# A change to a kernel

A Trainium2 kernel in Tile. Each change is traced through the code before it is run; then its result is given, and at the end why.

## The inputs

From the reference program:

~~~python
D_MODEL = 1024
BATCH = 1
SEQ = 256
DEPTH = 2
EPS = 1e-6
HEAD_DIM = 64
ATTN_PATTERNS = ((128, 1), (512, 4), (2048, 16))
N_ATTN_GROUPS = 3
HEADS_PER_GROUP = 8
N_ATTN_HEADS = N_ATTN_GROUPS * HEADS_PER_GROUP
ATTN_WIDTH = N_ATTN_HEADS * HEAD_DIM
ATTN_OUT_WIDTH = HEADS_PER_GROUP * HEAD_DIM
ROPE_THETA = 10000.0
SSD_WIDTH = 2 * D_MODEL
SSD_HEAD_DIM = 64
SSD_HEADS = SSD_WIDTH // SSD_HEAD_DIM
SSD_GROUPS = 8
SSD_HEADS_PER_GROUP = SSD_HEADS // SSD_GROUPS
SSD_STATE = 128
SSD_CHUNK = 128
SSD_CONV = 4
SSD_XBC_WIDTH = SSD_WIDTH + 2 * SSD_GROUPS * SSD_STATE
LRU_BLOCKS = 16
LRU_BLOCK_WIDTH = 80
LRU_WIDTH = LRU_BLOCKS * LRU_BLOCK_WIDTH
LRU_CONV = 4
LRU_C = 8.0
N_BRANCHES = 3
IN_SPLITS = (ATTN_WIDTH, ATTN_WIDTH, ATTN_WIDTH, SSD_WIDTH, SSD_XBC_WIDTH, SSD_HEADS,
             LRU_WIDTH, LRU_WIDTH, N_BRANCHES * D_MODEL)
IN_COLS = sum(IN_SPLITS)
MOE_GROUPS = 4
EXPERTS_PER_GROUP = 8
N_EXPERTS = MOE_GROUPS * EXPERTS_PER_GROUP
TOP_K = 2
~~~

The reference program's inputs, by name, type and shape:

~~~text
x: float32 [1, 256, 1024]
c: float32 [1, 1024]
positions: int32 [1, 256]
ada_w: float32 [2, 1024, 6144]
ada_b: float32 [2, 6144]
norm1_g: float32 [2, 1024]
norm2_g: float32 [2, 1024]
w_in: float32 [2, 1024, 16416]
ssd_conv_w: float32 [2, 4, 4096]
ssd_conv_b: float32 [2, 4096]
ssd_dt_bias: float32 [2, 32]
ssd_a_log: float32 [2, 32]
ssd_d: float32 [2, 32]
ssd_norm_g: float32 [2, 2048]
lru_conv_w: float32 [2, 4, 1280]
lru_conv_b: float32 [2, 1280]
lru_w_r: float32 [2, 16, 80, 80]
lru_b_r: float32 [2, 1280]
lru_w_i: float32 [2, 16, 80, 80]
lru_b_i: float32 [2, 1280]
lru_lambda: float32 [2, 1280]
w_br_attn: float32 [2, 512, 1024]
w_br_ssd: float32 [2, 2048, 1024]
w_br_lru: float32 [2, 1280, 1024]
w_out: float32 [2, 1024, 1024]
router_wg: float32 [2, 1024, 4]
router_bg: float32 [2, 4]
router_we: float32 [2, 1024, 4, 8]
router_be: float32 [2, 4, 8]
exp_w_gate: float32 [2, 32, 1024, 512]
exp_w_up: float32 [2, 32, 1024, 512]
exp_w_down: float32 [2, 32, 512, 1024]
final_g: float32 [1024]
~~~

## The kernel

This version passes the check below. Parts that the changes do not touch are left out, as marked.

~~~python
import math
from collections import deque
from contextlib import ExitStack, nullcontext
import numpy as np
import concourse.bass as bass
import concourse.tile as tile
from concourse import mybir
F32 = mybir.dt.float32
F32R = mybir.dt.float32r
I32 = mybir.dt.int32
AF = mybir.ActivationFunctionType
OP = mybir.AluOpType
AX = mybir.AxisListType
DEPTH = 2
EPS = 1e-6
NEG = -1e30
CAP = 64
N_PAGES, N_HALF = 42, 11
DENSE, BRANCH, OUT, MOE = (4, 8), (99, 9), (99, 4), (99, 0)
IF_AT, MOE_IF, MOE_CLAIM, MOE_LAST = 8, 6, 7, 3
LEAD, OUT_LEAD = 4, 3
Q0, K0, V0, Z0, X0, DT0, LG0, LX0, MG0 = 0, 1536, 3072, 4608, 6656, 10752, 10784, 12064, 13344
def _chunks():
    ch = []
    def put(kind, i, c0, n=512):
        ch.append((kind, i, [(c0, c0 + n)]))
# ... lines 27 to 51 left out
CHUNKS = _chunks()
CHUNK_W = [sum(hi - lo for lo, hi in pieces) for _, _, pieces in CHUNKS]
CHUNK_AT = [1024 * sum(CHUNK_W[:i]) for i in range(len(CHUNKS) + 1)]
def _straddles(i):
    return 0 < i < 10 and (128 * i) % 80 != 0
LRU_B = [0]
for _i in range(10):
    LRU_B.append(LRU_B[-1] + (4 if _straddles(_i) else 2))
_COLS = {}
# ... lines 61 to 65 left out
NCOL = _nc
MODC = _COLS["cw"][0]
_CONST = {}
# ... lines 69 to 71 left out
    def put(name, a):
        off = sum(p.shape[1] for p in parts)
        _CONST[name] = (off, off + a.shape[1])
        parts.append(np.ascontiguousarray(a, dtype=np.float32))
# ... lines 76 to 93 left out
CONSTS = _consts()
EARLY = _CONST["mask"][0]
def bc(ap, shape):
    return ap.to_broadcast(shape)
class Pages:
    def __init__(self, pool, n):
        self.pool, self.n, self.live, self.on_free = pool, n, 0, None
    def get(self, shape, dtype, name):
        assert self.live < self.n, name
        self.live += 1
        return self.pool.tile(shape, dtype, name=name, tag="page")
    def free(self, n=1):
        self.live -= n
        if self.on_free:
            self.on_free()
class Ring:
    def __init__(self, nc, pages, loads):
        self.nc, self.pages, self.loads = nc, pages, deque(loads)
        self.ready = deque()
        self.reserve = 0
        self.ahead = 8
        pages.on_free = self.pump
        self.on = False
    def start(self):
        self.on = True
        self.pump()
    def pump(self):
        while self.on and self.loads and len(self.ready) < self.ahead and self.pages.live < self.pages.n - self.reserve:
            self.issue()
    def issue(self):
        shape, src = self.loads.popleft()
        t = self.pages.get(shape, F32, "w")
        self.last = self.nc.sync.dma_start(t, src).ins
        self.ready.append(t)
    def take(self):
        if not self.ready:
            self.issue()
        t = self.ready.popleft()
        self.pump()
        return t
class Side:
    def __init__(self):
        self.clock, self.threads = 0, []
    def add(self, gen):
        self.threads.append([self.clock, gen])
    def tick(self, most=3):
        self.clock += 1
        n = 0
        for t in list(self.threads):
            if n >= most:
                break
            if t[0] <= self.clock:
                n += 1
                try:
                    t[0] = self.clock + next(t[1])
                except StopIteration:
                    self.threads.remove(t)
    def drain(self, keep=0):
        while len(self.threads) > keep:
            self.tick(99)
def trunk(tc, a, out):
    nc = tc.nc
    ctx = ExitStack()
    with ctx:
        cpool = ctx.enter_context(tc.tile_pool(name="const", bufs=1))
        small = ctx.enter_context(tc.tile_pool(name="small", bufs=1))
        ppool = ctx.enter_context(tc.tile_pool(name="pages", bufs=N_PAGES))
        psum = ctx.enter_context(tc.tile_pool(name="ps", bufs=1, space=bass.MemoryType.PSUM))
        Trunk(tc, nc, a, out, cpool, small, ppool, psum).run()
class Trunk:
    def __init__(self, tc, nc, a, out, cpool, small, ppool, psum):
        self.tc, self.nc, self.a, self.out = tc, nc, a, out
        self.cpool, self.small, self.psum = cpool, small, psum
        self.pages = Pages(ppool, N_PAGES)
        self.side = Side()
        self.table_op = None
    def const(self, name):
        lo, hi = _CONST[name]
        return self.cn[:, lo:hi]
    def col(self, l, name):
        lo, hi = _COLS[name]
        if lo < MODC:
            return self.modc[:, l, lo:hi]
        assert l == self.cols_of
        return self.cols[:, lo - MODC:hi - MODC]
    def k(self, shape, name, bufs=2, dtype=F32):
        return self.small.tile(shape, dtype, name=name, tag=name, bufs=bufs)
    def half(self, shape, name, dtype=F32):
        return self.small.tile(shape, dtype, name=name, tag="half", bufs=N_HALF)
    def warm(self, f, after):
        t = self.k([128, 1], "warm", 1)
        self.act(t, after, f, scale=0.0)
    def pm(self):
        t = self.psum.tile([128, 512], F32, name="pm", tag="pm", bufs=4)
        return t
    def ps(self):
        t = self.psum.tile([128, 512], F32, name="pside", tag="pside", bufs=4)
        return t
    def after(self, ins):
        return self.tc.issue_after(ins) if ins else nullcontext()
    def mm(self, o, l, r, start=True, stop=True):
        return self.nc.tensor.matmul(o, l, r, start=start, stop=stop, skip_group_check=True)
    def mm3(self, o, lh, ll, rh, rl, start, stop):
        self.mm(o, lh, rh, start, False)
        self.mm(o, lh, rl, False, False)
        self.mm(o, ll, rh, False, stop)
    def tr(self, o, i):
        self.nc.tensor.transpose(o, i, self.ident)
    def act(self, o, i, f, chain=False, **kw):
        if not chain and f in (AF.Copy, AF.Identity, AF.Square):
            self.nc.scalar.activation(out=o, in_=i, func=f, **kw)
            return
        with self.after(self.table_op):
            self.table_op = self.nc.scalar.activation(out=o, in_=i, func=f, **kw).ins
    def copy(self, o, i):
        self.nc.scalar.activation(out=o, in_=i, func=AF.Copy)
    def tt(self, o, x, y, op):
        self.nc.vector.tensor_tensor(out=o, in0=x, in1=y, op=op)
    def ts(self, o, x, s1, op0, s2=None, op1=None):
        if op1 is None:
            self.nc.vector.tensor_scalar(o, x, s1, None, op0=op0)
        else:
            self.nc.vector.tensor_scalar(o, x, s1, s2, op0=op0, op1=op1)
    def stt(self, o, x, s, y, op0, op1):
        self.nc.vector.scalar_tensor_tensor(out=o, in0=x, scalar=s, in1=y, op0=op0, op1=op1)
    def rmax(self, o, x):
        self.nc.vector.tensor_reduce(out=o, in_=x, axis=AX.X, op=OP.max)
    def rsum(self, o, x):
        self.nc.vector.tensor_reduce(out=o, in_=x, axis=AX.X, op=OP.add)
    def split_act(self, hi, lo, src):
        self.copy(hi, src)
        self.tt(lo, src, hi.bitcast(F32), OP.subtract)
    def run(self):
        nc, a = self.nc, self.a
        self.cn = self.cpool.tile([128, CONSTS.shape[1]], F32, name="cn")
        self.modc = self.cpool.tile([128, DEPTH, MODC], F32, name="modc")
        self.x = [self.pages.get([128, 1024], F32, f"x{b}") for b in range(2)]
        cT = self.cpool.tile([128, 8], F32, name="cT")
        pos = self.cpool.tile([128, 2], I32, name="pos")
        nc.scalar.dma_start(cT, a["c"])
        for b in range(2):
            nc.scalar.dma_start(self.x[b], a["x"][b * 128:(b + 1) * 128])
        nc.scalar.dma_start(self.modc, a["modc"])
        nc.scalar.dma_start(self.cn[:, 0:EARLY], a["consts"][:, 0:EARLY])
        nc.gpsimd.dma_start(pos, a["positions"])
        self.load_cols(0)
        self.ident = self.const("ident")
        self.eps = self.cpool.tile([128, 1], F32, name="eps")
        nc.vector.memset(self.eps, EPS)
        self.ler = self.cpool.tile([128, 128], F32R, name="ler")
        self.oner = self.cpool.tile([128, 1], F32R, name="oner")
        self.gtr = self.cpool.tile([128, 128], F32R, name="gtr")
        self.acol = [self.cpool.tile([128, 32], F32, name=f"acol{l}") for l in range(DEPTH)]
        ca = self.k([128, 8], "ca", 1)
        self.act(ca, cT, AF.Silu)
        self.c32 = self.cpool.tile([128, 8, 32], F32, name="c32")
        self.ca = ca
        jobs = self.jobs = [self.layer_jobs(l) for l in range(DEPTH)]
        loads = []
        for l in range(DEPTH):
            for phase in jobs[l]:
                loads += [j.loads[q] for j, q in phase if q is not None]
            loads += self.expert_loads(l)
        self.ring = Ring(nc, self.pages, loads)
        self.dense_claim()
        self.ring.reserve, self.ring.ahead = 6, 99
        self.ring.start()
        with self.after(self.ring.last):
            nc.sync.dma_start(self.cn[:, EARLY:], a["consts"][:, EARLY:])
        self.pos_in = pos
        for l in range(DEPTH):
            self.layer(l, jobs[l])
        self.final()
    def load_cols(self, l):
        self.cols = self.k([128, NCOL - MODC], "cols", 1)
        self.rows = self.k([128, 100], "rows", 1)
        self.nc.gpsimd.dma_start(self.cols, self.a["cols"][l])
        self.nc.gpsimd.dma_start(self.rows, self.a["rows"][l])
        self.cols_of = l
    def rope_tables(self, pos):
        nc = self.nc
        pf = self.k([128, 2], "pf", 1)
        nc.vector.tensor_copy(pf, pos)
        self.cos = self.cpool.tile([128, 2, 32], F32, name="cos")
        self.sin = self.cpool.tile([128, 2, 32], F32, name="sin")
        self.nsin = self.cpool.tile([128, 2, 32], F32, name="nsin")
        t = self.half([128, 2, 2, 32], "ang")
        ang, kk = t[:, 0], t[:, 1]
        for b in range(2):
            self.ts(ang[:, b], self.const("freq"), pf[:, b:b + 1], OP.mult)
        big = 12582912.0
        self.ts(kk, ang, 1.0 / (2 * math.pi), OP.mult, big, OP.add)
        self.ts(kk, kk, big, OP.subtract)
        c1 = 6.28125
        c2 = 0.0019350051879882812
        c3 = 2 * math.pi - c1 - c2
        for c in (c1, c2, c3):
            self.stt(ang, kk, -c, ang, OP.mult, OP.add)
        self.ts(ang, ang, math.pi - 1e-6, OP.min, -(math.pi - 1e-6), OP.max)
        self.act(self.sin, ang, AF.Sin)
        self.stt(kk, ang, -1.0, ang, OP.mult, OP.max)
        self.ts(kk, kk, -1.0, OP.mult, math.pi / 2, OP.add)
        self.act(self.cos, kk, AF.Sin)
        self.ts(self.nsin, self.sin, -1.0, OP.mult)
    def ada_job(self, l, n, kind, i):
        return Job(self, "ada", [([128, 2, 512], self.a["ada_w"][l, n, q]) for q in range(4)], (l, n, kind, i))
    def gate_page(self, l, i):
        g = self.gate[l, i] = self.pages.get([128, 1024], F32, "gate")
        src = self.a["ada_b"][l:l + 1, (2 + 3 * i) * 1024:(3 + 3 * i) * 1024]
        self.nc.gpsimd.dma_start(g, bass.AP(tensor=src.tensor, offset=src.offset, ap=[[0, 128], [1, 1024]]))
    def spread(self, p, row, start=True):
        self.mm(p, self.const("le")[0:1], row, start, True)
    def ada_finish(self, job):
        l, n, kind, i = job.arg
        co = self.half([128, 512], "cond")
        p = job.banks[0] if kind == "c" and l == self.l == 0 and i < 16 else self.ps()
        if kind == "g":
            self.copy(co, job.banks[0])
# ... lines 312 to 314 left out
            o = g[:, (i % 2) * 512:(i % 2) * 512 + 512]
            self.mm(p, bc(self.const("sel"), [128, 128]), co)
            self.tt(o, p, o, OP.add)
            return
        self.nc.vector.transpose(out=co, in_=job.banks[0])
        for b in range(4):
            self.mm(p[32 * b:32 * b + 32, 0:4], self.const("fold"), co.rearrange("p (t b r) -> p b t r", t=4, b=4)[:, b, :, 0])
        o = self.acol[l][:, i:i + 4]
        bias = {0: "bsc1", 8: "bsh1", 16: "bsc2", 24: "bsh2"}[i - i % 8]
        b = self.col(l, bias)[:, i % 8:i % 8 + 4]
        self.tt(o, p[:, 0:4], b, OP.add)
        if i < 8 or 16 <= i < 24:
            g = self.col(l, "n1" if i < 8 else "n2")[:, i % 8:i % 8 + 4]
            self.stt(o, o, 1.0, g, OP.add, OP.mult)
    def rstd(self, o, ss, n):
        self.act(o, ss, AF.Sqrt, scale=1.0 / n, bias=self.eps)
        self.nc.vector.reciprocal(o, o)
    def square(self, b, n, ss, junk):
        self.act(junk, self.x[b][:, 512 * n:512 * n + 512], AF.Square, accum_out=ss[:, n:n + 1])
        if n == 0:
            self.ts(ss[:, 0:1], ss[:, 0:1], 1.0 / 1024, OP.mult, EPS, OP.add)
    def rms(self, ss):
        r = self.k([128, 1], "rs", 4)
        self.act(r, ss[:, 1:2], AF.Sqrt, scale=1.0 / 1024, bias=ss[:, 0:1])
        self.nc.vector.reciprocal(r, r)
        return r
    def norm(self, b, junk):
        ss = self.k([128, 2], "ss", 4)
        for n in range(2):
            self.square(b, n, ss, junk[:, 512 * n:512 * n + 512])
        return self.rms(ss)
    def dense_claim(self):
        self.hT, self.hh, self.hl = [[self.pages.get([128, 4, 256], d, n) for h in range(2)]
                                     for n, d in (("hT", F32), ("hh", F32R), ("hl", F32R))]
    def dense_norm(self, l):
        self.dg = []
        for b in range(2):
            d = self.half([128, 128], "dg")
            self.ts(d, self.ident, self.norm(b, self.hh[b].rearrange("p k t -> p (k t)")), OP.mult)
            self.dg.append(d)
    def dense_x(self, h):
        for kp in (2 * h, 2 * h + 1):
            p = self.ps().rearrange("p (k t) -> p k t", k=2)
            for k in range(2):
                kc = 2 * kp + k
                for b in range(2):
                    self.mm(p[:, k, b * 128:(b + 1) * 128], self.x[b][:, kc * 128:(kc + 1) * 128], self.dg[b])
            self.dense_xT[kp] = p
    def dense_T(self, l, h):
        for i in range(2):
            s = slice(2 * i, 2 * i + 2)
            self.modulate(l, 0, 2 * h + i, self.dense_xT[2 * h + i])
            self.split_act(self.hh[h][:, s], self.hl[h][:, s], self.hT[h][:, s])
            self.prepare_to(2 * h + i + 1 if l else i + 1)
        self.pages.free()
    def modulate(self, l, which, kp, p):
        gs = self.acol[l][:, 16 * which:16 * which + 8]
        sh = self.acol[l][:, 16 * which + 8:16 * which + 16]
        for k in range(2):
            kc = 2 * kp + k
            o = self.hT[kc // 4][:, kc % 4]
            if k:
                self.act(o, p[:, k], AF.Identity, scale=gs[:, kc:kc + 1], bias=sh[:, kc:kc + 1])
            else:
                self.ts(o, p[:, k], gs[:, kc:kc + 1], OP.mult, sh[:, kc:kc + 1], OP.add)
    def x_T(self, kp, xn):
        p = self.ps().rearrange("p (k t) -> p k t", k=2)
        for k in range(2):
            kc = 2 * kp + k
            for b in range(2):
                self.tr(p[:, k, b * 128:(b + 1) * 128], xn[b][:, kc * 128:(kc + 1) * 128])
        return p
    def router_start(self, l):
        gs, sh = self.acol[l][:, 16:24], self.acol[l][:, 24:32]
        wr = self.k([128, 8, 36], "wr", 1)
        self.nc.gpsimd.dma_start(wr, self.a["w_router"][l])
        yield 1
        p = self.ps()
        for kc in range(8):
            self.mm(p[:, 0:36], bc(sh[:, kc:kc + 1], [128, 128]), wr[:, kc], kc == 0, kc == 7)
        self.rbias = self.k([128, 36], "rbias", 1)
        self.tt(self.rbias, p[:, 0:36], self.rows[:, 64:100], OP.add)
        self.tt(wr, wr, bc(gs[:, :, None], [128, 8, 36]), OP.mult)
        self.wr = wr
    def logits(self, n):
        if n == 0:
            self.lbank = self.pm()
        for kp in (2 * n, 2 * n + 1):
            p = self.x_T(kp, self.x)
            o = self.half([128, 2, 256], "xT")
            self.copy(o[:, 0], p[:, 0])
            self.nc.vector.tensor_copy(o[:, 1], p[:, 1])
            for k in range(2):
                kc = 2 * kp + k
                for b in range(2):
                    self.mm(self.lbank[:, b * 36:b * 36 + 36], o[:, k, b * 128:(b + 1) * 128], self.wr[:, kc], kc + b == 0, kc == 7)
    def layer_jobs(self, l):
# ... lines 412 to 418 left out
        for ci, (kind, i, _) in enumerate(CHUNKS):
            w = CHUNK_W[ci]
            at = a["w_in"][l:l + 1, CHUNK_AT[ci]:CHUNK_AT[ci + 1]].rearrange("o (q p k n) -> (o q) p k n", q=4, p=128, k=2)
            main.append(Job(self, "tok" if kind in "qkvm" else "feat", [([128, 2, w], at[q]) for q in range(4)], (l, kind, i), w))
            if ci == (2, 0)[l]:
                main.append(Job(self, "dt", [([128, 8, 32], a["w_dt"][l])], (l,)))
            if kind == "m":
                n, b = i
                lo, hi = {1: (0, 8), 0: (8, 10), 2: (10, 15)}[b]
                main.append(Job(self, "branch", [([128, 2, 512], a["w_br"][l, n, q]) for q in range(lo, hi)], (l, n, b)))
            if kind == "lg" and i == 1:
                main.append(Job(self, "lru", [([128, LRU_B[2 * q + 2] - LRU_B[2 * q], 128],
                                               a["lru_w"][l][:, LRU_B[2 * q]:LRU_B[2 * q + 2]]) for q in range(5)], (l,)))
            if ci >= (2, 0)[l] and extra:
                main.append(extra.pop(0))
            if kind in ("lx", "lxg", "lg") and gates:
                main.append(gates.pop(0))
        assert not extra and not gates
        loads = []
        for h in range(2):
            for n in range(2):
                loads += [([128, 2, 512], a["w_out"][l, n, 2 * h + q]) for q in range(2)]
        main.append(Job(self, "out", loads, (l,)))
        seq = [(j, q) for j in main for q in range(len(j.loads))]
        if l:
            return [seq]
        c = [[(j, q) for q in range(4)] for j in [self.ada_job(0, n, "c", i) for i, n in ((0, 2), (8, 0), (4, 3), (12, 1))]]
        B, C, X = ([(j, q) for q in range(4)] for j in (main[0], main[1], main[2]))
        return [c[0] + c[1][:3] + [(lambda: self.dense_x(0), None)] + c[1][3:],
                B[:2] + C[:1] + c[2] + c[3][:1] + [(lambda: self.dense_x(1), None)] + c[3][1:] + C[1:2] + X[:2],
                B[2:] + C[2:] + X[2:] + seq[12:]]
    def first_part(self, phases):
        l = 0
        self.dense_norm(l)
        self.nc.vector.tensor_copy(self.c32, bc(self.ca[:, :, None], [128, 8, 32]))
        self.rope_tables(self.pos_in)
        self.nc.vector.tensor_copy(self.ler, self.const("le"))
        self.nc.vector.tensor_copy(self.gtr, self.const("gt"))
        self.nc.vector.tensor_copy(self.oner, self.const("ones"))
        self.begin(phases[0])
        self.go_on()
        self.ring.ahead, self.ring.reserve = DENSE
        self.begin(phases[1], 0)
        self.dense_T(l, 0)
        self.go_on()
    def layer(self, l, phases):
        self.l = l
        self.dense_xT = {}
        self.layer_start(l)
        if l == 0:
            self.gate = {}
            E = mybir.EngineType
            with self.tc.manual_schedule(engines={E.PE, E.Activation, E.DVE, E.Pool}):
                self.first_part(phases)
        else:
            self.dense_norm(l)
            for h in range(2):
                self.dense_x(h)
        if l == 0:
            self.begin(phases[-1], 0)
        self.ring.ahead, self.ring.reserve = DENSE
        for h in range(1 - l, 2):
            self.dense_T(l, h)
        self.go_on()
        self.moe(l)
    def begin(self, jobs, lead=LEAD):
        self.seq, self.split_to = jobs, 0
        self.prepare_to(lead)
    def prepare_to(self, n):
        while self.split_to < min(n, len(self.seq)):
            j, q = self.seq[self.split_to]
            if q is not None:
                j.prepare(q)
            self.split_to += 1
    def go_on(self):
        pend = None
        for i, (j, q) in enumerate(self.seq):
            if q is None:
                j()
                continue
            if q == 0 and j.kind == "tok" and j.arg[1] == "m" and j.arg[2][1] != 1:
                self.ring.ahead, self.ring.reserve = BRANCH
            if j.kind == "out":
                self.ring.ahead, self.ring.reserve = OUT
                if q == 0:
                    self.xnh, self.xnl = [[self.pages.get([128, 1024], F32R, n) for b in range(2)] for n in ("xnh", "xnl")]
            self.prepare_to(i + (OUT_LEAD if j.kind == "out" else LEAD) + 1)
            j.product(q)
            if pend is not None:
                pend.finish()
                pend = None
            if q == len(j.loads) - 1:
                pend = j
            self.side.tick()
        if pend is not None:
            pend.finish()
        self.side.drain()
    def softplus(self, o, x, n):
        t = self.half([128, 4, n], "sp")
        u, s, q, p = (t[:, i] for i in range(4))
        self.stt(u, x, -1.0, x, OP.mult, OP.max)
        self.act(u, u, AF.Exp, scale=-1.0)
        self.ts(s, u, 2.0, OP.add)
        self.nc.vector.reciprocal(s, s)
        self.tt(s, s, u, OP.mult)
        self.tt(q, s, s, OP.mult)
        self.ts(p, q, 1.0 / 17, OP.mult)
        for c in (15, 13, 11, 9, 7, 5, 3):
            self.stt(p, p, 1.0 / c, q, OP.add, OP.mult)
        self.stt(p, p, 1.0, s, OP.add, OP.mult)
        self.ts(u, x, 0.0, OP.max)
        self.stt(o, p, 2.0, u, OP.mult, OP.add)
    def layer_start(self, l):
        self.xbc, self.yT, self.merged, self.rot = {}, {}, {}, {}
        self.lx, self.lg, self.vt = {}, {}, {}
        self.attn_left = 4
        self.ssd_done, self.rz = 0, None
        self.dt = None
    def dt_start(self, l, bank):
        t = self.half([128, 256], "dtT")
        self.copy(t, bank[:, 0:256])
        self.side.add(self.dt_part(l, t))
    def dt_part(self, l, dT):
        yield 1
        p = self.ps()
        for b in range(2):
            self.mm(p[:, b * 32:b * 32 + 32], dT[:, b * 128:(b + 1) * 128], self.const("fold"))
        xin = self.k([128, 74], "sp_x", 1)
        rows = self.rows
        for b in range(2):
            self.tt(xin[:, b * 32:b * 32 + 32], p[:, b * 32:b * 32 + 32], rows[:, 0:32], OP.add)
        self.ts(xin[:, 64:74], self.col(l, "lam"), -1.0, OP.mult)
        sp = self.k([128, 74], "sp_o", 2)
        self.softplus(sp, xin, 74)
        dt = sp[:, 0:64].rearrange("p (b h) -> p b h", b=2)
        self.k8 = self.k([128, 2, 10], "k8", 2)
        self.ts(self.k8[:, 0], sp[:, 64:74], 8.0, OP.mult)
        self.ts(self.k8[:, 1], sp[:, 64:74], -8.0, OP.mult)
        na = self.k([128, 32], "na", 1)
        self.act(na, rows[:, 32:64], AF.Exp)
        av = self.av = self.k([128, 2, 32], "av", 2)
        for b in range(2):
            self.stt(av[:, b], dt[:, b], -1.0, na, OP.mult, OP.mult)
        self.avp = self.k([128, 2, 2, 32], "avp", 2, F32R)
        self.split_act(self.avp[:, 0], self.avp[:, 1], av)
        yield 3
        p = self.ps()
        self.mm(p[:, 0:32], self.const("gt"), av[:, 0])
        self.dec = self.k([128, 32], "dec", 2)
        self.act(self.dec, p[:, 0:32], AF.Exp)
        self.dt = dt
    def chunk_done(self, job):
        l, kind, i = job.arg
        B = job.banks
        if kind in ("B", "C", "X"):
            page = self.pages.get([128, 4, 256], F32, "xbc" + kind)
            t0 = {"B": 16 + 4 * i, "C": 24 + 4 * i, "X": 4 * i}[kind]
            for t in range(4):
                self.conv(page[:, t], B[t // 2][:, (t % 2) * 256:(t % 2) * 256 + 256],
                          self.col(l, "cw")[:, (t0 + t) * 4:(t0 + t) * 4 + 4], self.col(l, "cb")[:, t0 + t:t0 + t + 1])
            self.act(page, page, AF.Silu)
            self.xbc[kind, i] = page
            if kind == "X" and i % 2:
                s = i // 2
# ... lines 583 to 622 left out
    def conv(self, o, src, w, b):
        self.act(o, src, AF.Identity, scale=w[:, 3:4], bias=b)
        for s in (1, 2, 3):
            self.stt(o[:, s:], src[:, :256 - s], w[:, 3 - s:4 - s], o[:, s:], OP.mult, OP.add)
    def rope(self, src, b):
        o = self.half([128, 6, 2, 32], "rot")
        t = self.half([128, 6, 2, 32], "rott")
        s4 = src[:, 0:384].rearrange("p (e h f) -> p e h f", e=2, h=6)
        self.tt(o.rearrange("p h e f -> p e h f"), s4, bc(self.cos[:, b][:, None, None, :], [128, 2, 6, 32]), OP.mult)
        self.tt(t[:, :, 0], s4[:, 1], bc(self.nsin[:, b][:, None, :], [128, 6, 32]), OP.mult)
        self.tt(t[:, :, 1], s4[:, 0], bc(self.sin[:, b][:, None, :], [128, 6, 32]), OP.mult)
        self.tt(o, o, t, OP.add)
        return o
    def attn_pair(self, l, hp):
        yield 1
        T = {}
# ... lines 639 to 652 left out
        sl = [slice(64 * j, 64 * j + 64) for j in range(2)]
# ... lines 654 to 661 left out
        for gs in ((0, 1), (2,)):
# ... lines 663 to 674 left out
        P = [[Pa[:, j], Pb[j]] for j in range(2)]
# ... lines 676 to 685 left out
        py = self.ps()
# ... lines 687 to 701 left out
        hi, lo = self.rot[0]
# ... lines 703 to 707 left out
    def ssd_groups(self, l, groups):
        yield 1
        while self.dt is None:
            yield 1
        for g in groups:
            yield from self.ssd_group(l, g)
        self.pages.free(2)
    def ssd_group(self, l, g):
        Bt = self.xbc["B", g // 4][:, g % 4]
        Ct = self.xbc["C", g // 4][:, g % 4]
        X = self.xbc["X", g // 2]
# ... lines 719 to 721 left out
        R = []
# ... lines 723 to 726 left out
        L = self.pages.get([128, 2, 4, 128], F32, "L")
        D = self.pages.get([128, 1024], F32, "D")
# ... lines 729 to 749 left out
        E = D[:, 768:1024].rearrange("p (j t) -> p j t", j=2)
# ... lines 751 to 783 left out
        hi = self.pages.get([128, 4, 256], F32R, "yzh")
        lo = self.pages.get([128, 4, 256], F32R, "yzl")
# ... lines 786 to 808 left out
    def third(self, u, name, dtype=F32):
        return self.pages.get([128, 4, 256], dtype, name) if u < 2 else self.half([128, 2, 256], name, dtype)
# ... lines 811 to 814 left out
        def x(i):
            return self.lx[i // 4][:, i % 4]
        def done(i):
            p = self.lp.pop(i)
            r, ig = self.lr[i // 4][:, i % 4], self.li[i // 4][:, i % 4]
            self.act(r, p[:, 0], AF.Sigmoid, bias=self.col(l, "lbr")[:, i:i + 1])
            self.act(ig, p[:, 1], AF.Sigmoid, bias=self.col(l, "lbi")[:, i:i + 1])
            self.act(self.lt[i // 4][:, i % 4], r, AF.Tanh, scale=self.k8[:, 0, i:i + 1])
            self.tt(ig, ig, x(i), OP.mult)
# ... lines 824 to 874 left out
    def wait(self, b):
        while b not in self.yT:
            self.side.tick(99)
        return self.yT[b]
    def branch_done(self, job):
        l, n, b = job.arg
        B = job.banks
# ... lines 882 to 911 left out
    def out_half(self, job, n):
        g = self.gate[job.arg[0], 0]
        sl = slice(512 * n, 512 * n + 512)
        for b in range(2):
            t = self.half([128, 512], "ot")
            self.tt(t, job.banks[2 * n + b], g[:, sl], OP.mult)
            self.tt(self.x[b][:, sl], self.x[b][:, sl], t, OP.add)
        if n == 0:
            self.ss = [self.k([128, 2], "ss", 4) for b in range(2)]
        for b in range(2):
            self.square(b, n, self.ss[b], self.half([128, 512], "sq"))
        self.logits(n)
    def out_done(self, job):
        self.out_half(job, 1)
        self.pages.free(5)
    def expert_loads(self, l):
        a, out = self.a, []
        for i in range(16):
            for w, nq in (("exp_g", 4), ("exp_u", 4), ("exp_d", 4)):
                for q in range(nq):
                    for e in (2 * i, 2 * i + 1):
                        out.append(([128, 2, 512], a[w][l, e, q]))
        return out
    def route(self, l, r):
        nc = self.nc
        R = self.half([128, 8, 64], "route")
# ... lines 938 to 942 left out
        for o, lo, hi in ((gl, 0, 4), (le.rearrange("p b g e -> p b (g e)"), 4, 36)):
# ... lines 944 to 952 left out
        def first_max(o, x, mx, wts, r, n):
            t = self.k([128, r, 1], f"rfm{r}", 2)
            self.rmax(mx, x)
            yield
            self.tt(o, x, bc(mx, [128, r, n]), OP.is_equal)
            yield
            self.tt(o, o, bc(wts[:, None, :], [128, r, n]), OP.mult)
            yield
            self.rmax(t, o)
            yield
            self.tt(o, o, bc(t, [128, r, n]), OP.is_equal)
            yield
        def experts():
            yield from first_max(o1, le, m1, self.const("w8"), 8, 8)
            self.stt(lx, o1, -3e38, le, OP.mult, OP.add)
            yield
            yield from first_max(o2, lx, m2, self.const("w8"), 8, 8)
        def groups():
            yield from first_max(oh, gl, m, self.const("w4"), 2, 4)
            self.tt(eg, gl, bc(m, [128, 2, 4]), OP.subtract)
            yield
            self.act(eg, eg, AF.Exp)
            yield
            self.rsum(pg, eg)
            yield
# ... lines 978 to 983 left out
        A = self.k([128, 2, 4, 8], "rA", 1, F32R)
# ... lines 985 to 988 left out
        ones = bc(self.oner, [128, 128])
# ... lines 990 to 1004 left out
        self.tt(w2, w1, e4, OP.mult)
        r8 = lambda ap: bc(ap.rearrange("p b g -> p (b g)")[:, :, None], [128, 8, 8])
        self.tt(o1, o1, r8(w1), OP.mult)
        self.tt(o2, o2, r8(w2), OP.mult)
# ... lines 1009 to 1012 left out
        def rest():
            self.stt(self.wo, self.pos, float(CAP) + 0.5, W, OP.is_gt, OP.mult)
            self.rmax(mf, p3[:, 0:32])
            nc.vector.tensor_copy(self.most, mf)
        return rest
    def moe(self, l):
        nc, ring, pages = self.nc, self.ring, self.pages
        r = []
        for b in range(2):
            r.append(self.rms(self.ss[b]))
        for b in range(2):
            self.act(self.xnh[b], self.x[b], AF.Copy, True, scale=r[b])
            self.stt(self.xnl[b], self.x[b], r[b], self.xnh[b].bitcast(F32), OP.mult, OP.subtract)
        self.warm(AF.Exp, r[1])
        rest = self.route(l, r)
        acol = self.acol[l]
        gs, sh = acol[:, 16:24], acol[:, 24:32]
        g2 = self.gate[l, 1]
        st = {}
        def gather(j):
            S = self.half([128, 2, 4, 64], "S", F32R)
            for b in range(2):
                self.tt(S[:, b], bc(self.const("slot")[:, None, :], [128, 4, 64]),
                        bc(self.pos[:, b, 4 * j:4 * j + 4][:, :, None], [128, 4, 64]), OP.is_equal)
            for kp in range(4):
                p = self.ps().rearrange("p (k s) -> p k s", k=2)
                for k in range(2):
                    kc = 2 * kp + k
                    for i, (b, part) in enumerate([(b, part) for b in range(2) for part in (self.xnh, self.xnl)]):
                        self.mm(p[:, k], part[b][:, kc * 128:(kc + 1) * 128], S[:, b].rearrange("p e s -> p (e s)"), i == 0, i == 3)
                for k in range(2):
                    kc = 2 * kp + k
                    o = xe[kc // 4][:, kc % 4]
                    if k % 2:
                        self.act(o, p[:, k], AF.Identity, scale=gs[:, kc:kc + 1], bias=sh[:, kc:kc + 1])
                    else:
                        self.ts(o, p[:, k], gs[:, kc:kc + 1], OP.mult, sh[:, kc:kc + 1], OP.add)
            st[j] = [xe, S]
        def ways_back(j):
# ... lines 1052 to 1056 left out
            ST = self.half([128, 2, 2, 128], "ST", F32R)
            nc.vector.tensor_copy(ST.rearrange("p i b t -> p (i b t)"), p)
            p = self.ps()
            for i in range(2):
# ... lines 1061 to 1064 left out
            ws = self.k([128, 2], "ws", 3)
            nc.vector.tensor_copy(ws, p[:, 0:2])
            st[j] = (st[j][0], ST, ws)
        def up_part(i):
# ... lines 1069 to 1071 left out
            for w in range(2):
                p = self.pm()
                for q in range(4):
                    wa, wb = ring.take(), ring.take()
                    for k in range(2):
                        kc = 2 * q + k
                        for e, wt in ((0, wa), (1, wb)):
                            self.mm(p[64 * e:64 * e + 64], xe[kc // 4][:, kc % 4, s0 + 64 * e:s0 + 64 * e + 64], wt[:, k], kc == 0, kc == 7)
                    pages.free(2)
                pb.append(p)
            av = self.half([128, 512], "ea")
            self.act(av, pb[0], AF.Silu)
            self.tt(av, av, pb[1], OP.mult)
            return av
        def turn(av):
            p = self.ps()
            for k in range(4):
                self.tr(p[:, k * 128:(k + 1) * 128], av[:, k * 128:(k + 1) * 128])
            aT = self.half([128, 4, 128], "eaT")
            self.copy(aT.rearrange("p k s -> p (k s)"), p)
            return aT
        def down_part(i, aT, last=False):
            yh, yl = ye
            ws = st[i // 2][2][:, i % 2:i % 2 + 1]
            for n in range(2):
                p = self.pm()
                for q in range(2):
                    wa, wb = ring.take(), ring.take()
                    for k in range(2):
                        kc = 2 * q + k
                        for e, wt in ((0, wa), (1, wb)):
                            self.mm(p[64 * e:64 * e + 64], aT[:, kc, 64 * e:64 * e + 64], wt[:, k], kc == 0, kc == 3)
                    pages.free(2)
                sl = slice(512 * n, 512 * n + 512)
                yt = self.half([128, 512], "yt")
                self.stt(yt, p, ws, g2[:, sl], OP.mult, OP.mult)
                self.split_act(yh[:, sl], yl[:, sl], yt)
                if last:
                    combine(i, n)
        def combine(i, n):
            ST = st[i // 2][1]
            sl = slice(512 * n, 512 * n + 512)
            for b in range(2):
                p = self.ps()
                self.mm(p, ST[:, i % 2, b], ye[0][:, sl], True, False)
                self.mm(p, ST[:, i % 2, b], ye[1][:, sl], False, True)
                self.tt(self.x[b][:, sl], self.x[b][:, sl], p, OP.add)
        xe = [pages.get([128, 4, 256], F32, "xe") for h in range(2)]
        ye = [pages.get([128, 1024], F32R, n) for n in ("yeh", "yel")]
        gather(0)
        ring.ahead, ring.reserve = MOE
        ring.pump()
        rest()
        for i in range(16):
            if i == IF_AT - 1:
                ring.reserve = MOE_IF
            if i == IF_AT:
                self.table_op = None
                self.overflow(l)
                self.table_op = None
                ring.reserve = MOE[1]
            if i == 13:
                ring.reserve = MOE_CLAIM
            av = up_part(i)
            if i == 15:
                self.warm(AF.Sqrt, av[:, 0:1])
            if i:
# ... lines 1139 to 1143 left out
            elif i + 1 < 16:
                gather(i // 2 + 1)
            if i == 14 and l + 1 == DEPTH:
                self.final_gain()
            if i == 14 and l + 1 < DEPTH:
                self.dense_claim()
            if i == 14:
                ring.reserve = MOE_LAST
            if i == 2 and l + 1 < DEPTH:
                self.load_cols(l + 1)
            down_part(i, aT, i == 15)
            if i == 15 and l + 1 < DEPTH:
                self.begin(self.jobs[l + 1][-1], 2)
        pages.free(9)
    def overflow(self, l):
        nc, tc, a = self.nc, self.tc, self.a
        flag = nc.values_load(self.most[0:1, 0:1], min_val=0, max_val=256)
        with tc.If(flag > CAP):
            hT = self.hT = [self.pages.get([128, 4, 256], F32, "hT") for h in range(2)]
            ow = [self.pages.get([128, 2, 512], F32, "ow") for q in range(4)]
            for kp in range(4):
                p = self.ps().rearrange("p (k t) -> p k t", k=2)
                for k in range(2):
                    fs = slice((2 * kp + k) * 128, (2 * kp + k) * 128 + 128)
                    for b in range(2):
                        for i, part in enumerate((self.xnh, self.xnl)):
                            self.mm(p[:, k, b * 128:(b + 1) * 128], part[b][:, fs].bitcast(F32), self.ident, i == 0, i == 1)
                self.modulate(l, 1, kp, p)
            with tc.For_i(0, 32, 1) as e:
                self.table_op = None
                pw = {}
                for w in ("exp_g", "exp_u"):
                    pw[w] = [self.pm(), self.pm()]
                    for q in range(4):
                        t = ow[q]
                        nc.sync.dma_start(t, a[w][l, bass.ds(e, 1), q].rearrange("o p k n -> (o p) k n"))
                        for k in range(2):
                            kc = 2 * q + k
                            for b in range(2):
                                self.mm(pw[w][b], hT[kc // 4][:, kc % 4, b * 128:(b + 1) * 128], t[:, k], kc == 0, kc == 7)
                aT = []
                for b in range(2):
                    av = self.half([128, 512], "oa")
                    self.act(av, pw["exp_g"][b], AF.Silu)
                    self.tt(av, av, pw["exp_u"][b], OP.mult)
                    p = self.ps()
                    for k in range(4):
                        self.tr(p[:, k * 128:(k + 1) * 128], av[:, k * 128:(k + 1) * 128])
                    t = self.half([128, 4, 128], "oaT")
                    self.copy(t.rearrange("p k s -> p (k s)"), p)
                    aT.append(t)
                for n in range(2):
                    pd = [self.pm(), self.pm()]
                    for q in range(2):
                        t = ow[2 * n + q]
                        nc.sync.dma_start(t, a["exp_d"][l, bass.ds(e, 1), 2 * n + q].rearrange("o p k n -> (o p) k n"))
                        for k in range(2):
                            kc = 2 * q + k
                            for b in range(2):
                                self.mm(pd[b], aT[b][:, kc], t[:, k], kc == 0, kc == 3)
                    sl = slice(512 * n, 512 * n + 512)
                    for b in range(2):
                        t = self.half([128, 512], "oy")
                        self.tt(t, pd[b], self.gate[l, 1][:, sl], OP.mult)
                        self.stt(self.x[b][:, sl], t, self.wo[:, b, bass.ds(e, 1)], self.x[b][:, sl], OP.mult, OP.add)
            self.pages.free(6)
    def final_gain(self):
        fg = self.fg = self.pages.get([128, 1024], F32, "fg")
        self.nc.gpsimd.dma_start(fg[0:1], self.a["final_g"])
        for n in range(2):
            p, sl = self.ps(), slice(512 * n, 512 * n + 512)
            self.spread(p, fg[0:1, sl])
            self.copy(fg[:, sl], p)
    def final(self):
        nc, fg = self.nc, self.fg
        for b in range(2):
            o = self.pages.get([128, 1024], F32, "o")
            r = self.norm(b, o)
            for n in range(2):
                sl = slice(512 * n, 512 * n + 512)
                self.stt(o[:, sl], self.x[b][:, sl], r, fg[:, sl], OP.mult, OP.mult)
                nc.sync.dma_start(self.out[b * 128:(b + 1) * 128, sl], o[:, sl])
class Job:
    def __init__(self, T, kind, loads, arg, width=512):
        self.T, self.kind, self.loads, self.arg, self.width = T, kind, loads, arg, width
        self.hl = {}
    def prepare(self, q):
        T = self.T
        w = T.ring.take()
        if self.kind in ("ada", "lru", "dt"):
            self.hl[q] = w
            return
        shape = self.loads[q][0]
        hi = T.pages.get(shape, F32R, "wh")
        lo = T.pages.get(shape, F32R, "wl")
        T.copy(hi, w)
        eng = T.nc.gpsimd if q % 2 and self.kind == "feat" and self.arg[1] in ("B", "C", "X") else T.nc.vector
        eng.tensor_tensor(out=lo, in0=w, in1=hi.bitcast(F32), op=OP.subtract)
        T.pages.free()
        self.hl[q] = (hi, lo)
    def product(self, q):
        T, nq = self.T, len(self.loads)
        if self.kind == "lru":
            T.lru_gates(self.arg[0], q, self.hl.pop(q))
            T.pages.free()
            return
        if self.kind == "ada":
            if q == 0:
                self.banks = [T.ps() if self.arg[0] == T.l == 0 and self.arg[2] == "c" and self.arg[3] < 16 else T.pm()]
            p, w = self.banks[0], self.hl[q]
            for k in range(2):
                kc = 2 * q + k
                r, j = divmod(kc, 4)
                T.mm(p[32 * j:32 * j + 32], T.c32[:, kc], w[:, k], r == 0, r == 1)
            T.pages.free()
            return
        if self.kind == "dt":
            p, w = T.ps(), self.hl.pop(q)
            for kc in range(8):
                r, j = divmod(kc, 4)
                for i, h in enumerate((T.hh, T.hl)):
                    T.mm(p[32 * j:32 * j + 32, 0:256], w[:, kc], h[kc // 4][:, kc % 4].bitcast(F32), r + i == 0, r + i == 2)
            T.pages.free()
            T.dt_start(self.arg[0], p)
            return
        hi, lo = self.hl.pop(q)
        if self.kind == "feat":
            if q == 0:
                self.banks = [T.ps(), T.ps()] if self.arg == (0, "X", 0) else [T.pm(), T.pm()]
            for t in range(4):
                o = self.banks[t // 2][:, (t % 2) * 256:(t % 2) * 256 + 256]
                for k in range(2):
                    kc = 2 * q + k
                    hh, hl = T.hh[kc // 4][:, kc % 4], T.hl[kc // 4][:, kc % 4]
                    ts = slice(t * 128, t * 128 + 128)
                    T.mm3(o, hi[:, k, ts], lo[:, k, ts], hh, hl, kc == 0 and t % 2 == 0, kc == 7)
        elif self.kind == "out":
            if q == 0:
                self.banks = []
            if q in (0, 2):
                self.banks += [T.pm() if q == 0 else T.ps() for _ in range(2)]
            h, n, k0 = q // 4, (q // 2) % 2, q % 2
            yh, yl = T.wait(3 + h)
            for b in range(2):
                bs = slice(b * 128, b * 128 + 128)
                for k in range(2):
                    kc = 2 * k0 + k
                    T.mm3(self.banks[2 * n + b], yh[0][:, kc, bs], yl[0][:, kc, bs], hi[:, k], lo[:, k],
                          h == 0 and kc == 0, h == 1 and kc == 3)
            if q == 6:
                T.out_half(self, 0)
        else:
            if q == 0:
                self.banks = [T.pm(), T.pm()]
            for b in range(2):
                bs = slice(b * 128, b * 128 + 128)
                for k in range(2):
                    kc = 2 * q + k
                    if self.kind == "tok":
                        yh, yl = T.hh, T.hl
                    else:
                        yh, yl = T.wait(self.arg[2])
                    T.mm3(self.banks[b][:, 0:self.width], yh[kc // 4][:, kc % 4, bs], yl[kc // 4][:, kc % 4, bs], hi[:, k], lo[:, k],
                          kc == 0, kc == 2 * nq - 1)
        T.pages.free(2)
    def finish(self):
        T = self.T
        if self.kind in ("lru", "dt"):
            return
        {"ada": T.ada_finish, "tok": T.chunk_done, "feat": T.chunk_done, "branch": T.branch_done,
         "out": T.out_done}[self.kind](self)
def _tiles(w, rows, n):
    lead = w.shape[:-2]
    k = len(lead)
    w = w.reshape(lead + (rows // 256, 2, 128, n, 512))
    return np.ascontiguousarray(w.transpose(tuple(range(k)) + (k + 3, k, k + 2, k + 1, k + 4)))
def lay_out(inp):
    L = DEPTH
    f = {k: np.asarray(v) for k, v in inp.items()}
    def cols(v):
        return v.reshape(L, -1, 128).transpose(0, 2, 1)
# ... lines 1325 to 1344 left out
        at, before = slice(128 * i, 128 * i + 128), slice(128 * i - 128, 128 * i)
# ... lines 1346 to 1373 left out
def kernel(**inputs):
# ... lines 1375 to 1378 left out
    for name, arr in lay_out(inputs).items():
        arrays[f"in_{name}_dram"] = arr
        args[name] = nc.dram_tensor(f"in_{name}_dram", arr.shape, mybir.dt.from_np(arr.dtype), kind="ExternalInput").ap()
    out = nc.dram_tensor("out_0_dram", (256, 1024), F32, kind="ExternalOutput").ap()
# ... lines 1383 to 1387 left out
~~~

## The check

Each version is built for the chip and then run in the instruction-level simulator with its race detector on. The run must end, and the outputs must be finite and agree with the reference within bounds. A version can fail by a data race, a semaphore race, a deadlock, NaN or inf, wrong values, a read of memory that it has not written, or a refusal by the build. The simulator fills memory that was never written with NaN and refuses most reads of bytes that still belong to an earlier tile. Tile gives a tile its slot at its first write; tiles of one tag take their slots in the order in which the code first writes them, while other ready work may be reordered; a deadlock over slots is found when the kernel is built.

## Change 1, to the kernel above

~~~diff
--- before.py
+++ after.py
@@ -231,10 +231,10 @@
         cT = self.cpool.tile([128, 8], F32, name="cT")
         pos = self.cpool.tile([128, 2], I32, name="pos")
         nc.scalar.dma_start(cT, a["c"])
+        nc.scalar.dma_start(self.cn[:, 0:EARLY], a["consts"][:, 0:EARLY])
         for b in range(2):
             nc.scalar.dma_start(self.x[b], a["x"][b * 128:(b + 1) * 128])
         nc.scalar.dma_start(self.modc, a["modc"])
-        nc.scalar.dma_start(self.cn[:, 0:EARLY], a["consts"][:, 0:EARLY])
         nc.gpsimd.dma_start(pos, a["positions"])
         self.load_cols(0)
         self.ident = self.const("ident")
@@ -360,12 +360,38 @@
                 for b in range(2):
                     self.mm(p[:, k, b * 128:(b + 1) * 128], self.x[b][:, kc * 128:(kc + 1) * 128], self.dg[b])
             self.dense_xT[kp] = p
+    def dense_late(self, n):
+        if n == 0:
+            self.ssn = [self.k([128, 2], "ss", 4) for b in range(2)]
+        for b in range(2):
+            self.square(b, n, self.ssn[b], self.hh[b].rearrange("p k t -> p (k t)")[:, 512 * n:512 * n + 512])
+        for kp in (2 * n, 2 * n + 1):
+            self.late_xT[kp] = self.x_T(kp, self.x)
+    def dense_scale(self):
+        p = self.pm()
+        for b in range(2):
+            d = self.half([128, 128], "dg")
+            self.ts(d, self.ident, self.rms(self.ssn[b]), OP.mult)
+            self.mm(p[:, b * 128:(b + 1) * 128], bc(self.const("ones"), [128, 128]), d)
+        self.rt = self.half([128, 256], "rt")
+        self.nc.vector.tensor_copy(self.rt, p[:, 0:256])
+    def dense_T_late(self, l, h):
+        gs, sh = self.acol[l][:, 0:8], self.acol[l][:, 8:16]
+        for i in range(2):
+            for k in range(2):
+                kc = 4 * h + 2 * i + k
+                t, hi, lo = (page[h][:, kc % 4] for page in (self.hT, self.hh, self.hl))
+                self.stt(t, self.late_xT[2 * h + i][:, k], gs[:, kc:kc + 1], self.rt, OP.mult, OP.mult)
+                self.act(hi, t, AF.Identity, bias=sh[:, kc:kc + 1])
+                self.stt(lo, t, sh[:, kc:kc + 1], hi.bitcast(F32), OP.add, OP.subtract)
+            self.prepare_to(2 * h + i + 1)
+        self.pages.free()
     def dense_T(self, l, h):
         for i in range(2):
             s = slice(2 * i, 2 * i + 2)
             self.modulate(l, 0, 2 * h + i, self.dense_xT[2 * h + i])
             self.split_act(self.hh[h][:, s], self.hl[h][:, s], self.hT[h][:, s])
-            self.prepare_to(2 * h + i + 1 if l else i + 1)
+            self.prepare_to(i + 1)
         self.pages.free()
     def modulate(self, l, which, kp, p):
         gs = self.acol[l][:, 16 * which:16 * which + 8]
@@ -449,8 +475,8 @@
                 B[2:] + C[2:] + X[2:] + seq[12:]]
     def first_part(self, phases):
         l = 0
+        self.nc.vector.tensor_copy(self.c32, bc(self.ca[:, :, None], [128, 8, 32]))
         self.dense_norm(l)
-        self.nc.vector.tensor_copy(self.c32, bc(self.ca[:, :, None], [128, 8, 32]))
         self.rope_tables(self.pos_in)
         self.nc.vector.tensor_copy(self.ler, self.const("le"))
         self.nc.vector.tensor_copy(self.gtr, self.const("gt"))
@@ -471,14 +497,15 @@
             with self.tc.manual_schedule(engines={E.PE, E.Activation, E.DVE, E.Pool}):
                 self.first_part(phases)
         else:
-            self.dense_norm(l)
-            for h in range(2):
-                self.dense_x(h)
+            self.dense_scale()
         if l == 0:
             self.begin(phases[-1], 0)
         self.ring.ahead, self.ring.reserve = DENSE
-        for h in range(1 - l, 2):
-            self.dense_T(l, h)
+        if l == 0:
+            self.dense_T(l, 1)
+        else:
+            for h in range(2):
+                self.dense_T_late(l, h)
         self.go_on()
         self.moe(l)
     def begin(self, jobs, lead=LEAD):
@@ -1108,6 +1135,12 @@
                 self.split_act(yh[:, sl], yl[:, sl], yt)
                 if last:
                     combine(i, n)
+                    if l + 1 < DEPTH:
+                        if n == 0:
+                            self.late_xT = {}
+                        self.dense_late(n)
+                    else:
+                        self.final_half(n)
         def combine(i, n):
             ST = st[i // 2][1]
             sl = slice(512 * n, 512 * n + 512)
@@ -1214,15 +1247,25 @@
             p, sl = self.ps(), slice(512 * n, 512 * n + 512)
             self.spread(p, fg[0:1, sl])
             self.copy(fg[:, sl], p)
+    def final_half(self, n):
+        if n == 0:
+            self.o = [self.pages.get([128, 1024], F32, "o") for b in range(2)]
+            self.ssn = [self.k([128, 2], "ss", 4) for b in range(2)]
+        sl = slice(512 * n, 512 * n + 512)
+        for b in range(2):
+            self.square(b, n, self.ssn[b], self.half([128, 512], "sq"))
+        for b in range(2):
+            self.tt(self.o[b][:, sl], self.x[b][:, sl], self.fg[:, sl], OP.mult)
     def final(self):
-        nc, fg = self.nc, self.fg
-        for b in range(2):
-            o = self.pages.get([128, 1024], F32, "o")
-            r = self.norm(b, o)
+        for b in range(2):
+            r = self.rms(self.ssn[b])
             for n in range(2):
-                sl = slice(512 * n, 512 * n + 512)
-                self.stt(o[:, sl], self.x[b][:, sl], r, fg[:, sl], OP.mult, OP.mult)
-                nc.sync.dma_start(self.out[b * 128:(b + 1) * 128, sl], o[:, sl])
+                o = self.o[b][:, 512 * n:512 * n + 512]
+                if b:
+                    self.ts(o, o, r, OP.mult)
+                else:
+                    self.act(o, o, AF.Copy, scale=r)
+                self.nc.sync.dma_start(self.out[b * 128:(b + 1) * 128, 512 * n:512 * n + 512], o)
 class Job:
     def __init__(self, T, kind, loads, arg, width=512):
         self.T, self.kind, self.loads, self.arg, self.width = T, kind, loads, arg, width
~~~

### Trace

1. The diff, hunk by hunk.
 - `run`: the DMA of `cn[:, 0:EARLY]` moves ahead of the two `x` loads on the scalar queue.
 - New `dense_late(n)`: "ss" tiles, squares with junk into `hh[b]`, and two transposed "pside" banks per call.
 - New `dense_scale`: one "pm" bank, two "dg" halves and one "rt" half.
 - New `dense_T_late`: fills hT, hh and hl from `late_xT`. In `dense_T`, `prepare_to(i + 1)` replaces the conditional.
 - `first_part`: the `c32` copy moves before `dense_norm`.
 - `layer`: layer 1 uses `dense_scale` and `dense_T_late`.
 - `down_part`: the last call adds `dense_late(n)` or `final_half(n)`.
 - `final_half` takes two "o" pages; `final` scales them and stores them.

2. Startup order. Does anything read `cn` or `x` before its load? `dense_norm` reads `self.ident` and `x[b]` long after both DMA lines in the code, and Tile tracks both writes. The `c32` copy reads `self.ca`, which `self.act(ca, cT, AF.Silu)` in `run` writes, and writes the `c32` tile allocated there. Under manual schedule DVE only meets the copy earlier. Its input depends on `cT`, not on anything DVE produces later, so no cycle arises.

3. Layer 0 path. The old loop `range(1 - l, 2)` for l=0 gave h=1 only, and the new branch calls `dense_T(l, 1)`. The old expression for l=0 was `i + 1`, the same as the new one. Equal.

4. Which columns does `dense_late` read? With n=0, `combine(15, 0)` has just added to `x[b][:, 0:512]`. The square takes 0:512, and kp 0 and 1 give kc 0..3, columns 0..511. With n=1, kp 2 and 3 give kc 4..7, columns 512..1023, after `combine(15, 1)`. No half is read before its final addition. Lines 1139-1143 are left out, so where the combine of pair 14 stands is not visible, but a combine for an earlier i would have to precede `down_part(15)`, since `ye` is overwritten there.

5. Pside banks: can four held transposes starve the pool of 4? At n=0, `combine(15, 0)` takes two banks and releases each after its add, then late_xT[0] and [1] hold two. At n=1, `combine(15, 1)` first writes two tiles in the remaining two banks. Its adds free them without needing the late reads. late_xT[2] and [3] then take those, so all four are held. The next readers are the `stt` lines of `dense_T_late`, which need `rt`. Between them stand `begin(..., 2)`, whose `prepare` uses pages only, `layer_start`, which has no tiles, and `dense_scale`, which takes `self.pm()`. The ada jobs and `dt` come only in `go_on`, after the readers in code. No ps request lies in between, so no cycle closes. The pm banks come free once the Silu and product of `up_part` and the `yt` reads of `down_part` are done.

6. Is `late_xT` defined? `self.late_xT = {}` is set at n == 0 before the call, and neither `layer_start` nor `layer`, which resets `dense_xT`, resets it. The keys written are 0,1 then 2,3; the reads are `2 * h + i` = 0,1,2,3.

7. Junk in `hh[b]`. `dense_claim` runs at i == 14 when l+1 < DEPTH, so the pages exist under `self.hh` at i = 15. b=0 writes hh[0] and b=1 writes hh[1], both in 512-column slices. They are rewritten by `self.act(hi, ...)`, tracked as WAW. Their first write moves ahead of the prepared "wh"/"wl" pages. Counted pages already include them from i = 14, so each page requested later still has a freed slot in the count. The count in layer 0 is unchanged.

8. Arithmetic of `dense_scale`. "ones" is one column, since `oner` [128,1] is copied from it. The broadcast lhsT of ones times diag(r) gives out[m, t] = r[t]. The second matmul starts with `start=True` in the same bank at columns 128:256. The Trainium skill, on PSUM, says first_mm clears bits over the bank but not data, and nothing accumulates on columns 0:128 afterwards, so both halves survive. `rt` is [128,256] with tokens along the free axis, matching `late_xT[...][:, k]`. Each d is written before its matmul.

9. `dense_T_late` with h=1, i=1, k=1: kc = 7, page index 3, bank late_xT[3][:, 1], whose kp=3 holds kc 6 and 7. t = x^T·gs·r, hi = round(t + sh), lo = (t + sh) − hi. The old path computed gs·(x·r)^T + sh and split it, which agrees up to rounding. hT now lacks the shift, so does anything read hT later? `product` uses hh and hl, and `overflow` rebinds `hT`. None of the printed readers needs the shift.
 Operands: one PSUM input and one SBUF input on VectorE, output F32 in SBUF, all starting at partition 0; the second `stt` has both inputs at partition 0. The per-partition bias on Identity matches `modulate`. `acol[1]` is filled by the ada jobs; the layer_jobs lines are partly left out, but the old `modulate(l, 0, ...)` read the same columns at this point.

10. Small pools. "ss" has 4 bufs. In layer 0, `self.ss` (2) was last read by `rms` at the head of `moe`, so ssn adds 2. Layer 1's `out_half` takes 2 more while ssn is dead after `dense_scale`. "rs": 4 bufs, with r[b] from moe and two new. "half": 11 slots; the two dg and rt come when S, ST, av and aT are in their last uses. Only rt stays through four small steps, and `prepare` asks for no half.

11. Final path. `final_gain` writes all of `fg` at i == 14, before `final_half(0)` at i == 15. The "o" pages: live is about 2 (x) + 9 + 1 (fg) plus at most the four last ring pages, then 2 more, against 42. Each half of o is written by `tt`, and `final` reads the whole. `rms` reads ss[:, 0:1], already turned to the first half's share of the mean plus EPS when n == 0, and ss[:, 1:2] at n = 1. For b=0, `AF.Copy` with `scale=r` is a form already used for `xnh`; b=1 uses `ts`. Result: (x·g)·r, the old product reordered. Each output DMA depends on its own scale op.

12. Activation tables. `warm(AF.Sqrt, ...)` precedes; Square, Identity and Copy go unchained, and ScalarE's shared filler functions include the cheap ones. The next chained op is Sqrt in `rms`, through `table_op`, which is not inside any If.

13. Weighing. The riskiest new access is holding all four pside banks across the layer boundary. It is closed by `p = self.pm()` in `dense_scale` and by the absence of any `self.ps()` before `dense_T_late`. The remaining doubt is in the left-out moe lines and the scheduler's slot order. The forecast is a pass.

Verdict before the run: it passes the check (chance of passing: 88 in 100).

### Result

The version passed the check. It also gave the right result on a Trainium2 chip.

## Why change 1 passed

A near version deadlocked:

~~~text
DeadlockException: Deadlock detected!
Tile pside_9290 (needed by I-9296, InstMatmult from kernel.py::195) is waiting for a slot of tag 'pside' (without tag= or offset=, a tile's tag is its name) of pool 'ps' (bufs=4); all of that tag's slots are held by pside_9217, pside_9222, pside_9258, pside_9263.
If the tiles on a line above must be live at the same time, raise bufs= for their tag or give some of them another tag.
  line 1426, in kernel: with tile.TileContext(nc) as tc:
~~~

From that version to this one:

~~~diff
--- before.py
+++ after.py
@@ -369,5 +369,5 @@
             self.late_xT[kp] = self.x_T(kp, self.x)
     def dense_scale(self):
-        p = self.ps()
+        p = self.pm()
         for b in range(2):
             d = self.half([128, 128], "dg")
~~~

The riskiest place is the layer boundary. `self.late_xT[kp] = self.x_T(kp, self.x)` runs for kp 0 to 3, and each `x_T` takes one "pside" bank. That tag has `bufs=4`. The banks are read only by `self.stt(t, self.late_xT[2 * h + i][:, k], gs[:, kc:kc + 1], self.rt, ...)`, which needs `rt`, and `rt` comes from the bank taken in `dense_scale`. There `p = self.pm()` draws on the other tag, also four deep. Its four earlier tiles, from `up_part` and `down_part`, are read by the Silu and product lines and by the `yt` line, none of which depends on `rt`. So `rt` is produced, the reads follow and the four banks come free. The two tiles of `combine(15, 1)` are first written before late_xT[2] and [3], and their adds release them.

The near version had `p = self.ps()` on that line. Its message shows pside_9290, needed by an InstMatmult, waiting while pside_9217, pside_9222, pside_9258 and pside_9263 hold all slots. The message does not name them, but the `dense_scale` line is the only difference from the version that builds, so pside_9290 is its bank and the four are late_xT[0] to [3], the banks held at that point. That bank waits for a release which waits for `rt`, which waits for that bank. The rule, that a tile waits for a slot of its own tag, comes from the message; the counts come from the code.

The trace in hindsight. Step 5 decided it: it counted four held banks, found that their readers need `rt`, and saw that `dense_scale` takes `self.pm()`. Step 13 named the same access and line. The near run confirms that this one line separates a build from a deadlock.



The pass settles the doubt about slot order in step 13 and, for this build, the page, "half" and "ss" counts of steps 7, 10 and 11. Step 4, on where the combine of pair 14 stands, and step 9, on who fills `acol[1]`, rested partly on left-out lines. The printed result agrees with both. The chip run also gave the right result.

To carry over. When a change keeps PSUM tiles alive until a later stage, count the held slots of their tag, and check that no tile needed before their first reader is taken from that same full tag.
